# A change to a kernel

A Trainium2 kernel in raw Bass. Each change is traced through the code before it is run; then its result is given, and at the end why.

## The inputs

From the reference program:

~~~python
D_MODEL = 1024
BATCH = 1
SEQ = 512
DEPTH = 1
CHUNK = 64
EPS = 1e-6
FFN_DIM = 2816
GLA_HEADS = 4
GLA_DK = D_MODEL // 2
GLA_DV = D_MODEL
GLA_HK = GLA_DK // GLA_HEADS
GLA_HV = GLA_DV // GLA_HEADS
GLA_GK_RANK = 16
GLA_GATE_NORM = 16.0
SSM_D_INNER = 2 * D_MODEL
SSM_HEADDIM = 64
SSM_HEADS = SSM_D_INNER // SSM_HEADDIM
SSM_GROUPS = 8
SSM_HPG = SSM_HEADS // SSM_GROUPS
SSM_DSTATE = 128
SSM_CONV = 4
SSM_CONV_DIM = SSM_D_INNER + 2 * SSM_GROUPS * SSM_DSTATE
ATT_HEADS = 16
ATT_HD = D_MODEL // ATT_HEADS
ATT_W = ATT_HEADS * ATT_HD
ATT_LEFT_CHUNKS = 8
ATT_MAX_REL = 256
N_BRANCH = 3
IN_SIZES = (GLA_DK, GLA_DK, GLA_DV, GLA_DV, GLA_GK_RANK, SSM_D_INNER, SSM_CONV_DIM, SSM_HEADS, ATT_W, ATT_W, ATT_W, N_BRANCH * D_MODEL)
N_IN = sum(IN_SIZES)
kernel_name = 'hybrid_gla_ssd_chunkattn_macaron'
F32 = jnp.float32
~~~

The reference program's inputs, by name, type and shape:

~~~text
x: float32 [1, 512, 1024]
ffn1_norm: float32 [1, 1024]
ffn1_w_gate: float32 [1, 1024, 2816]
ffn1_w_up: float32 [1, 1024, 2816]
ffn1_w_down: float32 [1, 2816, 1024]
mix_norm: float32 [1, 1024]
w_in: float32 [1, 1024, 15408]
gla_w_gk: float32 [1, 16, 512]
gla_b_gk: float32 [1, 512]
gla_norm: float32 [1, 256]
ssm_conv_w: float32 [1, 4, 4096]
ssm_conv_b: float32 [1, 4096]
ssm_dt_bias: float32 [1, 32]
ssm_A_log: float32 [1, 32]
ssm_D: float32 [1, 32]
ssm_norm: float32 [1, 2048]
attn_rel_bias: float32 [1, 513, 16]
gate_bias: float32 [1, 3072]
w_branch_gla: float32 [1, 1024, 1024]
w_branch_ssm: float32 [1, 2048, 1024]
w_branch_attn: float32 [1, 1024, 1024]
w_out: float32 [1, 1024, 1024]
ffn2_norm: float32 [1, 1024]
ffn2_w_gate: float32 [1, 1024, 2816]
ffn2_w_up: float32 [1, 1024, 2816]
ffn2_w_down: float32 [1, 2816, 1024]
final_norm: float32 [1024]
~~~

## The kernel

This version passes the check below. Parts that the changes do not touch are left out, as marked.

~~~python
from contextlib import ExitStack
import numpy as np
import concourse.bass as bass
from concourse import mybir
F32 = mybir.dt.float32
F32R = mybir.dt.float32r
ALU = mybir.AluOpType
ACT = mybir.ActivationFunctionType
P = 128
T = 512
D = 1024
KT = D // P
FFN = 2816
FT = FFN // P
TT = T // P
CH = 64
NCH = T // CH
HG = 4
# ... lines 19 to 21 left out
NQ = 4
# ... lines 23 to 29 left out
LR_ROWS = 96
# ... lines 31 to 35 left out
N_GLA = N_MERGE1 + 3 * KT
N_ATT = N_GLA + 6 * HG
N_MERGE2 = N_ATT + 6 * NQ
# ... lines 39 to 45 left out
W_GLA = W_MERGE1 + 2 * KT
W_ATT = W_GLA + 6 * HG
W_MERGE2 = W_ATT + 6 * NQ
MERGE2_HEAD = ((0, 0), (0, 1), (0, 2), (1, 0), (1, 1), (1, 2), (0, 3), (1, 3))
# ... lines 50 to 53 left out
class At:
    def __init__(self, k, i=0, per=0):
        self.k, self.i, self.per = k, i, per
    def __add__(self, d):
        return At(self.k + d, self.i, self.per)
    @property
    def value(self):
        return self.k + self.per * self.i if self.per else self.k
    @property
    def slot(self):
        return self.k % RING
    @property
    def turn(self):
        return self.k // RING + ((self.per // RING) * self.i if self.per else 0)
    @property
    def free(self):
        return self.turn + 1
    @property
    def read(self):
        return self.turn + 2
ROUND = {
    "scalar": {
        "conv_begun": 4, "conv_tanh": 4, "x_copied": 1, "b_copied": 1, "decay_exp": 1, "z_tanh": 2,
        "ssm_squares": 4, "ssm_hi": 2,
        "gla_exp": 1, "gla_kt_copied": 1, "gla_r_tanh": 2, "gla_squares": 4, "gla_hi": 2,
        "att_p": 4, "att_pt_a": 4, "att_hi": 2,
    },
    "vector": {
        "conv_const": 1, "group_const": 1, "group_norm": 1, "da_masked": 1, "xdt_ready": 1, "xte_ready": 1, "cb_masked": 1,
# ... lines 83 to 96 stand in the diff
def after(name, r, j=0):
    return PER[name] * (r + 1) + j + 1
def last(name, r):
    return PER[name] * (r + 1) + PER[name] if not isinstance(r, int) or r >= 0 else PER[name]
def build(nc, a, out):
    ctx = ExitStack()
    with ctx:
        def sb(name, shape, dt=F32, stack=None):
            return (stack or ctx).enter_context(nc.sbuf_tensor(name, shape, dt))
# ... lines 106 to 113 left out
        ident = sb("ident", [P, P])
# ... lines 115 to 119 left out
        LR = sb("LR", [LR_ROWS, T], F32R)
        var4 = sb("var4", [P, TT])
        rstd4 = sb("rstd4", [P, TT])
        SC = sb("SC", [P, 24, HS])
        gconv = sb("gconv", [P, 20])
# ... lines 125 to 135 stand in the diff
        sq_pool = sb("sq_pool", [P, T], F32, r)
        sq = sb("sq", [P, 2, T], F32, r)
        diag = sb("diag", [P, TT, P], F32, r)
        HH = sb("HH", [P, FT, T], F32R, r)
        HL = sb("HL", [P, FT, T], F32R, r)
        hid = sb("hid", [P, RING, T], F32, r)
        r.close()
        r = ExitStack()
        SH = sb("SH", [P, 2 * NG, T], F32R, r)
        SL = sb("SL", [P, 2 * NG, T], F32R, r)
        w = ExitStack()
        XT = sb("XT", [P, 2, T], F32, w)
        BT = sb("BT", [P, T], F32, w)
        CT = sb("CT", [P, T], F32, w)
        CV = sb("CV", [P, 2, T], F32, w)
        TH = sb("TH", [P, 2, T], F32, w)
        ZS = sb("ZS", [P, TT, 256], F32, w)
        prep = ExitStack()
        dtv = sb("dtv", [P, T], F32, prep)
        dtw = sb("dtw", [P, 6, P], F32, prep)
        prep.close()
# ... lines 157 to 172 left out
        w = ExitStack()
# ... lines 174 to 183 left out
        w.close()
        AH = sb("AH", [P, KT, T], F32R, r)
        AL = sb("AL", [P, KT, T], F32R, r)
        merged = sb("merged", [P, KT, T], F32, r)
        w = ExitStack()
# ... lines 189 to 194 left out
        QH = sb("QH", [P, T], F32, w)
        KH = sb("KH", [P, T], F32, w)
        KT_ = sb("KT_", [P, T], F32, w)
        w.close()
        w = ExitStack()
# ... lines 200 to 216 stand in the diff
        ML = sb("ML", [P, KT, T], F32R, w)
        w.close()
        r.close()
        G = ctx.enter_context(nc.psum_tensor("G", [P, 3, T], F32))
        I01 = ctx.enter_context(nc.psum_tensor("I01", [P, 2 * T], F32))
        I2 = ctx.enter_context(nc.psum_tensor("I2", [P, T], F32))
        I34 = ctx.enter_context(nc.psum_tensor("I34", [P, 2 * T], F32))
        sems = {}
# ... lines 225 to 246 left out
        bias_landed = [sem(f"bias_landed{s}") for s in range(2)]
        bias_masked = sem("bias_masked")
# ... lines 249 to 252 left out
        def inc(ins, name):
            return ins.then_inc(sems[name], 1)
        HID0, GATE0, RES0 = 2, 1, 2
        def update(c):
            bank, k = c % 2, c // 2 % 2
            return (I01, I34)[c // 4][:, bank * T + k * 256:bank * T + (k + 1) * 256]
        def bc(ap, n):
# ... lines 260 to 265 stand in the diff
            slabs = a["slabs"]
            def load(n):
                sp.dma_start(RAW[:, n.slot:n.slot + 1, :],
                             slabs[bass.ds(n.value, 1)].rearrange("s p c -> p s c")
                             ).then_inc(slab_landed[n.slot], 16)
# ... lines 271 to 288 left out
        def _(pool):
# ... lines 290 to 325 left out
            def ffn(f):
                def tile(ft, t):
                    pool.wait_ge(gate_ready, FT * f + ft + 1)
                    nc.gpsimd.tensor_tensor(hid[:, t, :], hid[:, t, :], rms[:], ALU.mult).then_inc(gate_rms, 1)
# ... lines 330 to 360 left out
            for m in range(POOL_SQUARES):
# ... lines 362 to 364 left out
                dst = sq_pool if m else acc_pool
                nc.gpsimd.tensor_tensor(dst[:], h[:, m, :], h[:, m, :], ALU.mult).then_inc(pool_squared, 1)
                if m:
                    pool.wait_ge(pool_squared, 2 * m)
                    nc.gpsimd.tensor_tensor(acc_pool[:], acc_pool[:], sq_pool[:], ALU.add).then_inc(pool_squared, 1)
            norm(0)
            pool.wait_ge(wgk_landed, 3 * 16)
            nc.gpsimd.tensor_copy(WGK[:], wgk_raw).then_inc(wgk_split, 1)
            pool.wait_ge(wgk_split, 1)
            nc.gpsimd.tensor_tensor(WGK[32:64, :], wgk_raw[32:64, :], WGK[32:64, :].bitcast(F32),
                                    ALU.subtract).then_inc(wgk_split, 1)
# ... lines 376 to 378 left out
            for m in range(KT):
                pool.wait_ge(uh_ready, 16 + m + 1)
                nc.gpsimd.tensor_tensor(UL[:, m, :], ut[:, m % 3, :], UH[:, m, :].bitcast(F32),
                                        ALU.subtract).then_inc(ul_ready, 1)
# ... lines 383 to 393 left out
            for s in range(2):
                nc.gpsimd.memset(bias[0:CH, s, T - CH:T], MASKED).then_inc(bias_masked, 1)
# ... lines 396 to 400 left out
        def _(pe):
            for name, k in ROUND["tensor"].items():
                pe.sem_inc(sems[name], k)
            mm = nc.tensor.matmul
            def need_slab(n):
                pe.wait_ge(split_lo, n.value + 1)
            def blocks(dst, n, k0, k1, RH, RL, begin, end):
# ... lines 408 to 414 left out
            def fm(dst, n, RH, RL):
                need_slab(n)
                blocks(dst, n, 0, KT, RH, RL, True, True).then_inc(slab_done, 1)
# ... lines 418 to 444 left out
            def tm_tile(n, wn, j, thirds=range(3)):
# ... lines 446 to 448 left out
                dst = G[:, (wn + j // 2).slot, (j % 2) * 256:(j % 2 + 1) * 256]
# ... lines 450 to 503 left out
            def half(c):
                return slice(CH * (c % 2), CH * (c % 2) + CH)
# ... lines 506 to 511 left out
            def dt_sums():
# ... lines 513 to 516 left out
                for c in range(NCH):
                    dst = I2[:, 32 * (c // 2):32 * (c // 2) + 32] if c % 2 else \
# ... lines 519 to 569 left out
            def turn_back(src, dst, ready, g, done):
                pe.wait_ge(sems[ready], last(ready, g))
                for f in range(2):
                    for j in range(TT):
                        ins = nc.tensor.transpose(dst[:, f * T + j * P:f * T + (j + 1) * P],
                                                  src[:, j, f * P:(f + 1) * P], ident[:])
                inc(ins, done)
# ... lines 577 to 600 left out
            def output_part(n, wn, k0, k1, RH, RL, begin, end, block0=0):
                for which, (W, R) in enumerate(((WH, RH), (WH, RL), (WL, RH))):
                    for k in range(k0, k1):
                        b = block0 + k - k0
                        ins = mm(G[:, wn.slot, :], W[:, n.slot, b * P:(b + 1) * P], R[:, k, :],
                                 start=begin and which == 0 and k == k0, stop=end and which == 2 and k == k1 - 1)
                if end:
                    ins.then_inc(slab_done, 1)
# ... lines 609 to 650 left out
            for hd in range(HG):
                dst = (I01[:, 0:T], I01[:, T:], I34[:, 0:T], I34[:, T:])[hd]
# ... lines 653 to 662 left out
            def gla_a(hd):
# ... lines 664 to 670 left out
                for j in range(TT):
                    ins = nc.tensor.transpose(I34[:, j * P:(j + 1) * P], KT_[:, j * P:(j + 1) * P], ident[:])
                inc(ins, "gla_kt_turned")
            def gla_u(hd):
# ... lines 675 to 678 left out
                for c in range(4):
                    ins = mm(update(c), KK[half(c), c // 2, :], GV[half(c), c // 2, :],
                             start=True, stop=True)
                inc(ins, "gla_u_done")
                for c in range(4, 7):
                    ins = mm(update(c), KK[half(c), c // 2, :], GV[half(c), c // 2, :],
                             start=True, stop=True)
                inc(ins, "gla_u_done")
            def gla_o(hd):
# ... lines 688 to 690 left out
                for c in range(NCH):
                    j, s = c // 2, half(c)
                    dst = I01[s, j * 256:(j + 1) * 256]
                    mm(dst, GA[s, j, :], GV[s, j, :], start=True, stop=False)
                    ins = mm(dst, QT[:, c * CH:(c + 1) * CH], GS[:, c, :], start=False, stop=True)
                inc(ins, "gla_o_done")
            GLA_KINDS = ("fm", "tm", "fm", "tm")
            project(At(N_GLA), At(W_GLA), GLA_KINDS, {})
            pe.wait_ge(gk_dve, GK_EVICTED)
            for hd in range(HG - 1):
# ... lines 701 to 745 stand in the diff
                for k in range(begin, end):
                    if q == NQ:
                        merge2_piece(k)
                    elif k < 24:
                        n, wn = At(N_ATT + 6 * q + k // 6), At(W_ATT + 6 * q + k // 6)
                        if k % 6 == 0:
                            bank_free(wn)
                        fm_piece(G[:, wn.slot, :], n, UH, UL, k % 6)
                    else:
                        n, wn = At(N_ATT + 6 * q + 4), At(W_ATT + 6 * q + 4)
                        if k == 24:
                            bank_free(wn)
                            bank_free(wn + 1)
                        j, third = divmod(k - 24, 3)
                        tm_tile(n, wn, j, (third,))
            hd = HG - 1
            for begin, end, then in (
                    (0, 6, lambda: gla_a(hd)), (6, 10, lambda: gla_u(hd)), (10, 18, lambda: gla_o(hd)),
                    (18, 28, lambda: turn_back(GO, I34, "gla_o_ready", hd, "gla_turned"))):
                att_pieces(0, begin, end)
                then()
            att_pieces(0, 28, PIECES)
            BRANCH = ((UH, UL), (GH, GL), (UH, UL), (AH, AL))
            def merge2_part(kind, n, wn):
                output(n, wn, *BRANCH[kind])
            def merge2_piece(k):
                kind, n, wn = MERGE2_HEAD[k // 6][1], At(N_MERGE2 + k // 6), At(W_MERGE2 + k // 6)
                if k % 6 == 0:
# ... lines 774 to 793 stand in the diff
                    merge2_part(k % 4, At(N_MERGE2 + 8 + k, i, 12), At(W_MERGE2 + 8 + k, i, 12))
            fm_fresh(I01[:, 0:T], At(N_OUT), 0, (MH, ML, mh_ready, ml_ready))
            for m in range(1, KT):
                pe.wait_ge(h_updated, 8 + m + 1)
                fm(I01[:, (m % 2) * T:(m % 2 + 1) * T], At(N_OUT + m), MH, ML)
# ... lines 799 to 802 left out
        def _(act):
# ... lines 804 to 809 left out
            A = nc.scalar.activation
            def hi(n):
                if isinstance(n.value, int) and n.value >= N_SLABS:
                    return
                act.wait_ge(slab_landed[n.slot], 16 * n.turn + 16)
                if n.k >= RING:
                    act.wait_ge(slab_done, n.value - RING + 1)
                nc.scalar.copy(WH[:, n.slot, :], RAW[:, n.slot, :]).then_inc(split_hi, 1)
            def raw_hi(m, stage):
# ... lines 819 to 823 left out
                A(UH[:, bass.ds(m, 1), :].rearrange("p a t -> p (a t)"), h[:, bass.ds(m, 1), :].rearrange("p a t -> p (a t)"),
                  ACT.Copy, scale=cst[:, bass.ds((C_N1, C_NM, C_N2)[k] + m, 1)]).then_inc(uh_ready, 1)
            def square(m, k, slot, wait=True):
# ... lines 827 to 830 left out
                A(sq[:, slot, :], h[:, bass.ds(m, 1), :].rearrange("p a t -> p (a t)"), ACT.Square).then_inc(squared, 1)
# ... lines 832 to 836 left out
            def ffn(f):
                n0, nd = (N_FFN1, N_DOWN1) if f == 0 else (N_FFN2, N_DOWN2)
                act.preload_act_table_set("silu_and_others")
                def tile(ft, n, t):
# ... lines 841 to 843 left out
                    A(hid[:, t, :], hid[:, t, :], ACT.Silu).then_inc(gate_ready, 1)
# ... lines 845 to 867 left out
            def dt_exp():
                act.wait_ge(dt_dve, DT_ABS)
                A(dtw[:, 2, :], dtw[:, 1, :], ACT.Exp, scale=-1.0).then_inc(dt_act, 1)
                A(minus_a[:], cst[:, C_ALOG:C_ALOG + HS], ACT.Exp).then_inc(dt_act, 1)
            def decay_exps():
                act.wait_ge(dt_pe, 2)
                flat = SC[:].rearrange("p r h -> p (r h)")
                A(flat[:, 12 * HS:16 * HS], I01[:, T:T + 128], ACT.Exp).then_inc(dt_act, 1)
                A(flat[:, 8 * HS:12 * HS], I01[:, T + 128:T + 256], ACT.Exp).then_inc(dt_act, 1)
                for odd, src in enumerate((I01[:, T + 256:T + 384], I2[:, 0:128])):
                    A(SC[:, 16 + odd:24:2, :], src.rearrange("p (c h) -> p c h", h=HS), ACT.Exp).then_inc(dt_act, 1)
            def conv_begin(p, t, n, wn):
# ... lines 880 to 886 left out
                inc(A(CV[:, t % 2, :], XT[:, t, :] if raw else G[:, wn.slot, :], ACT.Identity,
                      bias=gconv[:, 5 * t + 4:5 * t + 5], scale=gconv[:, 5 * t + 3:5 * t + 4]), "conv_begun")
# ... lines 889 to 918 left out
            def evict_hi(src, dstH, k0, scale, turned, g, name):
                act.wait_ge(sems[turned], last(turned, g))
                for f in range(2):
                    inc(A(dstH[:, bass.ds(k0 + f, 1), :].rearrange("p a t -> p (a t)"), src[:, f * T:(f + 1) * T],
                          ACT.Copy, scale=scale[f]), name)
            ssm_norm_cols = [ggrp[:, f:f + 1] for f in range(2)]
            gla_norm_cols = [cst[:, C_GN + f:C_GN + f + 1] for f in range(2)]
            def gate_tanh(wn, slot, n, col):
                act.wait_ge(slab_done, n.value + 1)
                A(gate_th[:, slot, :], G[:, wn.slot, :], ACT.Tanh, bias=half_gate_bias[:, bass.ds(col, 1)],
                  scale=0.5).then_inc(g_free[wn.slot], 1)
# ... lines 930 to 941 left out
            for m in range(KT):
# ... lines 943 to 946 left out
                nc.scalar.copy(UH[:, m, :], ut[:, m % 3, :]).then_inc(uh_ready, 1)
            hi(At(N_SMALL + 5))
            act.wait_ge(half_bias, 1)
            def ssm_first():
# ... lines 951 to 957 left out
                nc.scalar.copy(LR[:], dtv[0:LR_ROWS, :]).then_inc(lr_split, 1)
# ... lines 959 to 989 left out
            for hd in range(HG):
                act.wait_ge(gk_dve, 2 * (hd + 1))
                A(EX[:, hd, :], EX[:, hd, :], ACT.Exp, scale=-1.0).then_inc(gk_act, 1)
                act.wait_ge(gk_act, 2 * hd + 1)
                A(EX[:, hd, :], EX[:, hd, :], ACT.Ln, bias=1.0).then_inc(gk_act, 1)
# ... lines 995 to 1012 left out
            def gla_proj(p, n, wn, inner):
                act.wait_ge(slab_done, n.value + 1)
                act.wait_ge(sems["gla_qt"], last("gla_qt", p - 1))
                nc.scalar.copy(QR[:], G[:, wn.slot, :]).then_inc(g_free[wn.slot], 1)
# ... lines 1017 to 1033 left out
                for s in range(2):
                    inc(A(GTH[:, s, :], G[:, (wn + 4 + s).slot, :], ACT.Tanh, scale=0.5), "gla_r_tanh")
                hi(n + 7)
                hi(n + 8)
                if inner is not None:
                    evict_hi(I34, GH, 2 * inner, gla_norm_cols, "gla_turned", inner, "gla_hi")
            def gla_squares(hd):
                act.wait_ge(sems["gla_o_done"], after("gla_o_done", hd))
                squares(lambda j: I01[:, j * 256:(j + 1) * 256], gla_dump, gss4, "gla_squares", hd)
            for p in range(HG):
                gla_proj(p, At(N_GLA + 6 * p), At(W_GLA + 6 * p), p - 1 if p else None)
            def load_bias(hd):
                s = hd % 2
                if hd >= 2:
                    act.wait_ge(sems["att_scored"], 16 * ((hd - 2) // 4 + 1) + 4 * ((hd - 2) % 4) + 4)
                else:
                    act.wait_ge(bias_masked, s + 1)
                act.dma_start(bias[0:CH, s, 0:T - CH], a["rel"][hd, 0:CH, 0:T - CH]).then_inc(bias_landed[s], 16)
                act.dma_start(bias[CH:P, s, :], a["rel"][hd, CH:P, :]).then_inc(bias_landed[s], 16)
            def att_out(q, t, n, wn):
                act.wait_ge(slab_done, n.value + t + 1)
                par, kind, f = q % 2, t % 2, t // 2
                act.wait_ge(sems["att_pv"], last("att_pv", q - 2) if q >= 2 else PER["att_pv"])
                dst = (AQ, AK)[kind][par][:, f, :]
                if kind == 0:
                    ins = nc.scalar.mul(dst, G[:, (wn + t).slot, :], ATT_SCALE)
                else:
                    ins = nc.scalar.copy(dst, G[:, (wn + t).slot, :])
                ins.then_inc(g_free[(wn + t).slot], 1)
            def att_v(q, n, wn):
# ... lines 1064 to 1084 stand in the diff
            load_bias(1)
            att_out(0, 0, n, wn)
            act.wait_ge(sems["gla_kt_turned"], after("gla_kt_turned", hd))
            inc(nc.scalar.copy(KK[:].rearrange("p j c -> p (j c)"), I34[:, 0:T]), "gla_kt_copied")
            hi(n + 3)
            att_out(0, 1, n, wn)
            hi(n + 4)
            att_out(0, 2, n, wn)
            hi(n + 5)
            gla_squares(hd)
            att_out(0, 3, n, wn)
            hi(n + 6)
            evict_hi(I34, GH, 2 * hd, gla_norm_cols, "gla_turned", hd, "gla_hi")
            att_v(0, n, wn)
            def merge2_part(nt, kind, n, wn, ahead=True):
                if kind in (0, 2):
                    if not isinstance(nt, int) or nt:
                        act.wait_ge(m_final if kind else m_sum, nt)
                    gate_tanh(wn, kind // 2, n, kind * KT + nt)
                if kind == 3:
                    act.wait_ge(m_final, nt + 1)
                    A(MH[:, bass.ds(nt, 1), :].rearrange("p a t -> p (a t)"),
                      merged[:, bass.ds(nt, 1), :].rearrange("p a t -> p (a t)"), ACT.Copy,
# ... lines 1108 to 1134 stand in the diff
            merge2_part(*MERGE2_HEAD[7], At(N_MERGE2 + 7), None)
            with act.Fori(0, 2) as i:
                for k in range(12):
                    merge2_part(3 * i + k // 4 + 2, k % 4, At(N_MERGE2 + 8 + k, i, 12), At(W_MERGE2 + 8 + k, i, 12))
            for m in range(KT):
                raw_hi(m, 3)
                hi(At(N_OUT + m + 3))
# ... lines 1142 to 1145 left out
        def _(dve):
# ... lines 1147 to 1155 left out
            def lo(n):
                if isinstance(n.value, int) and n.value >= N_SLABS:
                    return
                dve.wait_ge(split_hi, n.value + 1)
                V.tensor_tensor(WL[:, n.slot, :], RAW[:, n.slot, :], WH[:, n.slot, :].bitcast(F32),
                                ALU.subtract).then_inc(split_lo, 1)
            def accumulate(m, k, slot):
                dve.wait_ge(squared, 8 * k + m + 1)
                dve.wait_ge(acc_updated, RES0 + 8 * k + m)
                V.tensor_tensor(acc[:], acc[:], sq[:, slot, :], ALU.add).then_inc(acc_updated, 1)
# ... lines 1166 to 1168 left out
            def raw_lo(m, stage):
                dve.wait_ge(uh_ready, 8 * stage + m + 1)
                col = (C_N1, C_NM, None, C_N2)[stage]
                V.scalar_tensor_tensor(tile_of(UL, m), tile_of(h, m), cst[:, bass.ds(col + m, 1)],
                                       tile_of(UH, m).bitcast(F32), ALU.mult, ALU.subtract).then_inc(ul_ready, 1)
            def norm_rms(k):
                dve.wait_ge(norm_sums, k + 1)
                V.tensor_scalar(var4[:], I2[:, 0:TT], 1.0 / D, EPS, ALU.mult, ALU.add).then_inc(norm_var, 1)
# ... lines 1177 to 1179 left out
            def take_rms(k):
                dve.wait_ge(norm_bc, k + 1)
                V.tensor_copy(rms[:], I34[:, 0:T]).then_inc(rms_ready, 1)
                dve.wait_ge(rms_ready, k + 1)
            def residual(m, k, n, bank, scale):
                dve.wait_ge(slab_done, n.value + 1)
                V.scalar_tensor_tensor(tile_of(h, m), I01[:, bank * T:(bank + 1) * T], scale, tile_of(h, m),
                                       ALU.mult, ALU.add).then_inc(h_updated, 1)
            def ffn(f):
                n0, nd = (N_FFN1, N_DOWN1) if f == 0 else (N_FFN2, N_DOWN2)
                def tile(ft, n, t):
# ... lines 1191 to 1195 left out
                    V.tensor_tensor(hid[:, t, :], G[:, n.slot, :], rms[:], ALU.mult).then_inc(gate_scaled, 1)
# ... lines 1197 to 1203 left out
                    V.tensor_tensor(tile_of(HL, ft), hid[:, t, :], tile_of(HH, ft).bitcast(F32),
                                    ALU.subtract).then_inc(hl_ready, 1)
# ... lines 1206 to 1225 left out
            def dt_logits():
                v, size = dtw[:, 0, :], dtw[:, 1, :]
                dve.wait_ge(dt_pe, 1)
                V.tensor_tensor(v.rearrange("p (j h) -> p j h", h=HS),
                                I01[:, 0:128].rearrange("p (j h) -> p j h", h=HS),
                                over_tiles(cst[:, C_DTB:C_DTB + HS]), ALU.add).then_inc(dt_dve, 1)
                dve.wait_ge(dt_dve, 1)
                V.scalar_tensor_tensor(size, v, -1.0, v, ALU.mult, ALU.max).then_inc(dt_dve, 1)
            def dt_reciprocal():
                dve.wait_ge(dt_act, 1)
                V.tensor_scalar(dtw[:, 3, :], dtw[:, 2, :], 2.0, None, ALU.add).then_inc(dt_dve, 1)
                dve.wait_ge(dt_dve, 3)
                V.reciprocal(dtw[:, 5, :], dtw[:, 3, :]).then_inc(dt_dve, 1)
# ... lines 1239 to 1244 left out
            def raw_evict(t, n, wn):
                dve.wait_ge(slab_done, n.value + 1)
                V.tensor_tensor(XT[:, t, :], G[:, wn.slot, :], rms[:], ALU.mult).then_inc(g_free[wn.slot], 1)
            def norm_mixer():
# ... lines 1249 to 1258 left out
                V.tensor_tensor(dtv[:], G[:, 0, :], rms[:], ALU.mult).then_inc(g_free[0], 1)
# ... lines 1260 to 1286 left out
            def conv_taps(p, t, n, wn, taps_back=(1, 2, 3)):
                raw = isinstance(p, int) and t < 2
                cv, src = CV[:, t % 2, :], XT[:, t, :] if raw else G[:, wn.slot, :]
# ... lines 1290 to 1300 left out
            def conv_silu(p, t):
# ... lines 1302 to 1307 left out
                dst = (XT[:, 0, :], XT[:, 1, :], BT[:], CT[:])[t]
# ... lines 1309 to 1372 left out
            def evict_lo(src, dH, dL, k0, scale, hi_name, g, name):
                for f in range(2):
                    dve.wait_ge(sems[hi_name], after(hi_name, g, f))
                    inc(V.scalar_tensor_tensor(tile_of(dL, k0 + f), src[:, f * T:(f + 1) * T], scale[f],
                                               tile_of(dH, k0 + f).bitcast(F32), ALU.mult, ALU.subtract), name)
            def take_output(wn, gate_wn, n, slot, nt):
                dve.wait_ge(g_free[gate_wn.slot], gate_wn.read)
                dve.wait_ge(slab_done, n.value + 1)
                dst = gate_th[:, slot, :] if nt is None else tile_of(merged, nt)
                V.scalar_tensor_tensor(dst, gate_th[:, slot, :], 1.0, G[:, wn.slot, :],
                                       ALU.add, ALU.mult).then_inc(g_free[wn.slot], 1)
            def merge2_part(nt, kind, n, wn, gate_wn):
                if kind in (1, 3):
                    take_output(wn, gate_wn, n, kind // 2, None)
                    dve.wait_ge(g_free[wn.slot], wn.read)
                    if kind == 3:
                        dve.wait_ge(m_sum, nt + 1)
                    V.tensor_tensor(tile_of(merged, nt), tile_of(merged, nt), gate_th[:, kind // 2, :],
                                    ALU.add).then_inc(m_final if kind == 3 else m_sum, 1)
                if kind == 3:
                    dve.wait_ge(mh_ready, nt + 1)
                    V.scalar_tensor_tensor(tile_of(ML, nt), tile_of(merged, nt), 0.5, tile_of(MH, nt).bitcast(F32),
                                           ALU.mult, ALU.subtract).then_inc(ml_ready, 1)
                lo(n + 3)
            def merge2_head(k):
                nt, kind = MERGE2_HEAD[k]
                gate = MERGE2_HEAD.index((nt, kind - kind % 2))
                merge2_part(nt, kind, At(N_MERGE2 + k), At(W_MERGE2 + k), At(W_MERGE2 + gate))
# ... lines 1401 to 1414 left out
            def ssm_first():
# ... lines 1416 to 1428 left out
                V.tensor_tensor(LR[64:LR_ROWS, :], dtv[64:LR_ROWS, :], LR[64:LR_ROWS, :].bitcast(F32),
                                ALU.subtract).then_inc(lr_ready, 1)
# ... lines 1431 to 1480 left out
            for hd in range(HG):
                src = (I01[:, 0:T], I01[:, T:], I34[:, 0:T], I34[:, T:])[hd]
                V.tensor_scalar(BB[:, hd, :], src, cst[:, C_GB + hd:C_GB + hd + 1], None, ALU.add).then_inc(gk_dve, 1)
# ... lines 1484 to 1496 left out
            for hd in range(HG):
                dve.wait_ge(gk_act, 2 * hd + 2)
                V.scalar_tensor_tensor(TB[:, hd % 2, :], BB[:, hd, :], 0.0, EX[:, hd, :], ALU.min,
                                       ALU.subtract).then_inc(gk_dve, 1)
                k += 1
                dve.wait_ge(gk_dve, k)
                V.tensor_tensor_scan(BB[:, hd, :], RM[:], TB[:, hd % 2, :], 0.0, ALU.mult, ALU.add).then_inc(gk_dve, 1)
# ... lines 1504 to 1508 left out
            def gla_proj(p, n, wn, inner):
# ... lines 1510 to 1532 left out
                for s in range(2):
                    dve.wait_ge(sems["gla_r_tanh"], after("gla_r_tanh", p, s))
                    V.scalar_tensor_tensor(GR[:, 2 * s:2 * s + 2, :].rearrange("p j c -> p (j c)"), GTH[:, s, :], 1.0,
                                           G[:, (wn + 4 + s).slot, :], ALU.add,
# ... lines 1537 to 1539 left out
                if inner is not None:
                    evict_lo(I34, GH, GL, 2 * inner, gla_norm_cols, "gla_hi", inner, "gla_lo")
            def gla_a_chain(hd):
                dve.wait_ge(sems["gla_a_done"], after("gla_a_done", hd))
                inc(V.tensor_tensor(GA[:], I2[:, 0:256].rearrange("p (j t) -> p j t", t=CH),
                                    causal[:].unsqueeze(1).to_broadcast([P, TT, CH]), ALU.mult), "gla_a_masked")
                for c in range(7):
# ... lines 1547 to 1550 left out
                    inc(V.scalar_tensor_tensor(GS[:, c + 1, :], GS[:, c, :], EL[:, c:c + 1], u, ALU.mult, ALU.add),
                        "gla_chain")
            def gla_out(hd):
                dve.wait_ge(sems["gla_squares"], last("gla_squares", hd))
                inc(V.tensor_scalar(var4[:], gss4[:], 4.0 / 256, 4 * EPS, ALU.mult, ALU.add), "gla_var")
                dve.wait_ge(sems["gla_rstd"], last("gla_rstd", hd))
                dve.wait_ge(sems["gla_turned"], last("gla_turned", hd - 1))
                for j in range(TT):
                    inc(V.scalar_tensor_tensor(GO[:, j, :], I01[:, j * 256:(j + 1) * 256], rstd4[:, j:j + 1],
# ... lines 1560 to 1597 stand in the diff
            lo(At(N_ATT + 4))
            lo(At(N_ATT + 5))
# ... lines 1600 to 1628 stand in the diff
                for k in range(12):
                    wn = At(W_MERGE2 + 8 + k, i, 12)
                    merge2_part(3 * i + k // 4 + 2, k % 4, At(N_MERGE2 + 8 + k, i, 12), wn, wn + (-(k % 2)))
            clear_acc(2)
# ... lines 1633 to 1640 left out
            for m in range(KT):
                V.scalar_tensor_tensor(h[:, m, :], h[:, m, :], cst[:, C_NF + m:C_NF + m + 1], I34[:, 0:T],
# ... lines 1643 to 1647 left out
P_OFF = {3: 0, 2: 512, 0: 896, 1: 1024}
PT_OFF = {0: 0, 1: 512, 3: 896, 2: 1024}
# ... lines 1650 to 1670 left out
    for at in (0, 32, 64):
# ... lines 1672 to 1735 left out
~~~

## The check

Each version is built for the chip and then run in the instruction-level simulator with its race detector on. The run must end, and the outputs must be finite and agree with the reference within bounds. A version can fail by a data race, a semaphore race, a deadlock, NaN or inf, wrong values, a read of memory that it has not written, or a refusal by the build. The simulator fills memory that was never written with NaN and refuses most reads of bytes that still belong to an earlier tile. The race detector takes semaphore waits and drains, with what follows from them, as order. Queue order serves between TensorE's matmuls and transposes, except in the row-tile case below; on another engine it does not order a compute instruction's write after an earlier compute instruction's read, whatever the distance. It also counts as data races, when nothing orders them, two engines on one PSUM bank and 32-partition quadrant, reads included; two matmuls from different row tiles of one tiling mode into one bank and quadrant; and two Pool instructions in which different Q7 cores both read or both write the same 16 partitions, the cores being counted from each operand's start partition. A wait on an engine's compute instruction covers its earlier compute instructions. Most reads of SBUF or PSUM bytes last written under another tensor's name are refused, padding included.

## Change 1, to the kernel above

~~~diff
--- before.py
+++ after.py
@@ -83,14 +83,14 @@
         "m_ready": 1, "conv_done": 4, "ssm_chain": 13, "ssm_y": 4, "ssm_var": 1, "ssm_scaled": 4, "ssm_lo": 2,
         "gla_t": 2, "gla_qh": 1, "gla_qt": 1, "gla_kh": 1, "gla_a_masked": 1, "gla_chain": 7, "gla_var": 1,
         "gla_o_ready": 4, "gla_lo": 2,
-        "att_scored": 16, "att_neg": 4, "att_recip": 4, "att_pt_b": 8, "att_o": 4, "att_lo": 2,
+        "att_scored": 16, "att_neg": 4, "att_recip": 4, "att_scaled": 16, "att_pt_b": 6, "att_lo": 2,
     },
     "gpsimd": {"xd_ready": 1, "ssm_rstd": 1, "gla_rstd": 1},
     "tensor": {
         "xb_turned": 1, "seg_done": 1, "cb_done": 1, "u_done": 2, "intra_done": 1, "inter_done": 1,
         "ssm_turned": 1,
         "gla_a_done": 1, "gla_kt_turned": 1, "gla_u_done": 2, "gla_o_done": 1, "gla_turned": 1,
-        "att_s": 4, "att_turned": 4, "att_pv": 4, "att_o_turned": 1,
+        "att_s": 2, "att_turned": 4, "att_pv": 2,
     },
 }
 PER = {name: k for sems in ROUND.values() for name, k in sems.items()}
@@ -125,11 +125,16 @@
         ggrp = sb("ggrp", [P, 6])
         gsc = sb("gsc", [P, 24, HPG])
         minus_a = sb("minus_a", [P, HS])
-        ut = sb("ut", [P, 3, T])
+        early = ExitStack()
+        ut = sb("ut", [P, 3, T], F32, early)
         gate_th = ut
         wgk_raw = ut[0:LR_ROWS, 2, :]
-        WGK = sb("WGK", [LR_ROWS, 512], F32R)
-        rms = sb("rms", [P, T])
+        WGK = sb("WGK", [LR_ROWS, 512], F32R, early)
+        rms = sb("rms", [P, T], F32, early)
+        early.close()
+        sb("gates_kept", [P, 2, T])
+        bias = sb("bias", [P, 2, T])
+        AV = [sb("AV0", [P, 2, 256]), None]
         r = ExitStack()
         acc = sb("acc", [P, T], F32, r)
         acc_pool = sb("acc_pool", [P, T], F32, r)
@@ -200,17 +205,16 @@
         AQ, AK = [None, None], [None, None]
         AQ[0] = sb("AQ0", [P, 2, T], F32, w)
         AK[0] = sb("AK0", [P, 2, T], F32, w)
-        AV = sb("AV", [P, TT, 256], F32, w)
-        bias = sb("bias", [P, 2, T], F32, w)
+        AV[1] = sb("AV1", [P, 2, 256], F32, w)
         AQ[1] = sb("AQ1", [P, 2, T], F32, w)
         AK[1] = sb("AK1", [P, 2, T], F32, w)
-        PR = sb("PR", [P, 1280], F32, w)
-        PT = sb("PT", [P, 1280], F32, w)
-        AO = sb("AO", [P, TT, 256], F32, w)
-        mx = sb("mx", [P, TT], F32, w)
-        ngm = sb("ngm", [P, TT], F32, w)
-        rs = sb("rs", [P, TT], F32, w)
-        rc = sb("rc", [P, TT], F32, w)
+        PR = sb("PR", [P, 2, 1280], F32, w)
+        PT = sb("PT", [P, 2, 2 * T], F32, w)
+        PT2 = sb("PT2", [P, 2, 256], F32, w)
+        mx = sb("mx", [P, 2, TT], F32, w)
+        ngm = sb("ngm", [P, 2, TT], F32, w)
+        rs = sb("rs", [P, 2, TT], F32, w)
+        rc = sb("rc", [P, 2, TT], F32, w)
         w.close()
         w = ExitStack()
         MH = sb("MH", [P, KT, T], F32R, w)
@@ -260,6 +264,10 @@
             return ap.unsqueeze(len(ap.shape)).to_broadcast(list(ap.shape) + [n])
         def over_tiles(ap):
             return ap.unsqueeze(1).to_broadcast([P, TT, HS])
+        def head_psum(e, col, width):
+            if col < 2 * T:
+                return (I01, I34)[e][:, col:col + width]
+            return I2[:, 256 * e + col - 2 * T:256 * e + col - 2 * T + width]
         block = ctx.enter_context(nc.Block())
         @block.sync
         def _(sp):
@@ -701,45 +709,44 @@
                 project(At(N_GLA + 6 * (hd + 1)), At(W_GLA + 6 * (hd + 1)), GLA_KINDS, {
                     0: lambda: gla_a(hd), 1: lambda: gla_u(hd), 4: lambda: gla_o(hd),
                     8: lambda: turn_back(GO, I34, "gla_o_ready", hd, "gla_turned")})
-            def att_s(q, e):
-                f, s, par = e // 2, slice(CH * (e % 2), CH * (e % 2) + CH), q % 2
-                if e == 0:
+            def att_s(q, f):
+                par = q % 2
+                if f == 0:
                     for t in range(4):
                         bank_read(At(W_ATT + 6 * q + t))
                     if q == 0:
                         pe.wait_ge(sems["gla_lo"], last("gla_lo", HG - 1))
-                pe.wait_ge(sems["att_o"], after("att_o", q, e - 1))
-                for i in (3, 2, 0, 1):
-                    dst = {3: I01[:, 0:512], 2: I01[:, 512:896], 0: I01[:, 896:1024], 1: I2[:, 0:256]}[i]
-                    ins = mm(dst, AQ[par][s, f, i * P:(i + 1) * P], AK[par][s, f, 0:(i + 1) * P],
-                             start=True, stop=True)
+                pe.wait_ge(sems["att_lo"], after("att_lo", q, f - 1))
+                for e, i in ((1, 1), (0, 3), (1, 3), (0, 2), (1, 2), (0, 1), (1, 0), (0, 0)):
+                    s = half(e)
+                    ins = mm(head_psum(e, P_OFF[i], (i + 1) * P), AQ[par][s, f, i * P:(i + 1) * P],
+                             AK[par][s, f, 0:(i + 1) * P], start=True, stop=True)
                 inc(ins, "att_s")
-            def att_turn(q, e):
-                pe.wait_ge(sems["att_p"], after("att_p", q, e))
-                if q == 0 and e == 0:
-                    pass
-                elif e == 0:
-                    pe.wait_ge(sems["att_lo"], last("att_lo", q - 1))
-                else:
-                    pe.wait_ge(sems["att_pt_b"], after("att_pt_b", q, 2 * (e - 1) + 1))
-                    pe.wait_ge(sems["att_pt_a"], after("att_pt_a", q, e - 1))
-                for i in range(TT):
-                    for b in range(i + 1):
-                        col = PT_OFF[b] + (i - b) * P
-                        dst = I34[:, col:col + P] if b != 2 else I2[:, 256 + (i - b) * P:256 + (i - b + 1) * P]
-                        ins = nc.tensor.transpose(dst, PR[:, P_OFF[i] + b * P:P_OFF[i] + (b + 1) * P], ident[:])
+            def turn_blocks(e, blocks):
+                for b in blocks:
+                    for i in range(b, TT):
+                        ins = nc.tensor.transpose(head_psum(e, PT_OFF[b] + (i - b) * P, P),
+                                                  PR[:, e, P_OFF[i] + b * P:P_OFF[i] + (b + 1) * P], ident[:])
+                return ins
+            def att_turn(q, f, e):
+                pe.wait_ge(sems["att_scaled"], 16 * (q + 1) + 8 * f + 4 * e + 4)
+                ins = turn_blocks(e, (0, 1, 3))
+                if e == 1:
+                    turn_blocks(0, (2,))
+                    ins = turn_blocks(1, (2,))
                 inc(ins, "att_turned")
-            def att_pv(q, e):
-                if e == 0:
+            def att_pv(q, f):
+                if f == 0:
                     for t in (4, 5):
                         bank_read(At(W_ATT + 6 * q + t))
-                pe.wait_ge(sems["att_pt_a"], after("att_pt_a", q, e))
-                pe.wait_ge(sems["att_pt_b"], after("att_pt_b", q, 2 * e + 1))
-                for i in range(TT):
-                    for b in range(i + 1):
-                        col = PT_OFF[b] + (i - b) * P
-                        ins = mm(I01[:, i * CH:(i + 1) * CH], PT[:, col:col + P], AV[:, b, e * CH:(e + 1) * CH],
-                                 start=b == 0, stop=b == i)
+                pe.wait_ge(sems["att_pt_a"], after("att_pt_a", q, 2 * f + 1))
+                pe.wait_ge(sems["att_pt_b"], after("att_pt_b", q, 3 * f + 2))
+                for b in range(TT):
+                    for e in range(2):
+                        src = PT2[:, e, :] if b == 2 else PT[:, e, PT_OFF[b]:PT_OFF[b] + (TT - b) * P]
+                        hd = 2 * f + e
+                        ins = mm(I01[half(e), b * P:T], AV[b // 2][:, b % 2, hd * CH:(hd + 1) * CH], src,
+                                 start=b == 0, stop=b == TT - 1)
                 inc(ins, "att_pv")
             PIECES = 36
             def att_pieces(q, begin, end):
@@ -774,20 +781,22 @@
                     bank_free(wn)
                 fm_piece(G[:, wn.slot, :], n, *BRANCH[kind], k % 6)
             for q in range(NQ):
-                for e in range(4):
-                    att_s(q, e)
-                    att_pieces(q + 1, 9 * e, 9 * e + 6)
-                    att_turn(q, e)
-                    att_pieces(q + 1, 9 * e + 6, 9 * e + 8)
-                    att_pv(q, e)
-                    att_pieces(q + 1, 9 * e + 8, 9 * e + 9)
-                turn_back(AO, I34, "att_o", q, "att_o_turned")
+                for f in range(2):
+                    k = 18 * f
+                    att_s(q, f)
+                    att_pieces(q + 1, k, k + 8)
+                    att_turn(q, f, 0)
+                    att_pieces(q + 1, k + 8, k + 11)
+                    att_turn(q, f, 1)
+                    att_pieces(q + 1, k + 11, k + 14)
+                    att_pv(q, f)
+                    att_pieces(q + 1, k + 14, k + 18)
             n, wn = At(N_MERGE2 + 6), At(W_MERGE2 + 6)
             bank_free(wn)
             need_slab(n)
-            output_part(n, wn, 0, KT - 2, AH, AL, True, False)
+            output_part(n, wn, 0, KT - 1, AH, AL, True, False)
             pe.wait_ge(sems["att_lo"], last("att_lo", NQ - 1))
-            output_part(n, wn, KT - 2, KT, AH, AL, False, True, KT - 2)
+            output_part(n, wn, KT - 1, KT, AH, AL, False, True, KT - 1)
             merge2_part(MERGE2_HEAD[7][1], n + 1, wn + 1)
             with pe.Fori(0, 2) as i:
                 for k in range(12):
@@ -1064,21 +1073,24 @@
                 act.wait_ge(slab_done, n.value + 6)
                 act.wait_ge(sems["att_pv"], last("att_pv", q - 1))
                 for s in range(2):
-                    nc.scalar.copy(AV[:, 2 * s:2 * s + 2, :].rearrange("p j c -> p (j c)"),
+                    nc.scalar.copy(AV[s][:].rearrange("p j c -> p (j c)"),
                                    G[:, (wn + 4 + s).slot, :]).then_inc(g_free[(wn + 4 + s).slot], 1)
                 hi(n + 7)
                 hi(n + 8)
-            def att_exp(q, e):
-                act.wait_ge(sems["att_neg"], after("att_neg", q, e))
+            def att_exp(q, f, e):
+                act.wait_ge(sems["att_neg"], after("att_neg", q, 2 * f + e))
                 for i in range(TT):
                     o = P_OFF[i]
-                    ins = A(PR[:, o:o + (i + 1) * P], PR[:, o:o + (i + 1) * P], ACT.Exp, bias=ngm[:, i:i + 1],
-                            accum_out=rs[:, i:i + 1])
+                    ins = A(PR[:, e, o:o + (i + 1) * P], PR[:, e, o:o + (i + 1) * P], ACT.Exp, bias=ngm[:, e, i:i + 1],
+                            accum_out=rs[:, e, i:i + 1])
                 inc(ins, "att_p")
-            def att_pt(q, e):
-                act.wait_ge(sems["att_turned"], after("att_turned", q, e))
-                act.wait_ge(sems["att_pv"], after("att_pv", q, e - 1))
-                inc(nc.scalar.copy(PT[:, 0:T], I34[:, 0:T]), "att_pt_a")
+            def att_pt(q, f, e):
+                act.wait_ge(sems["att_turned"], after("att_turned", q, 2 * f + e))
+                act.wait_ge(sems["att_pv"], after("att_pv", q, f - 1))
+                inc(nc.scalar.copy(PT[:, e, 0:T], (I01, I34)[e][:, 0:T]), "att_pt_a")
+            def att_hi(q, f):
+                act.wait_ge(sems["att_pv"], after("att_pv", q, f))
+                inc(nc.scalar.copy(AH[:, 2 * q + f, :], I01[:, 0:T]), "att_hi")
             hd = HG - 1
             n, wn = At(N_ATT), At(W_ATT)
             load_bias(0)
@@ -1108,27 +1120,33 @@
                       scale=0.5).then_inc(mh_ready, 1)
                 if ahead:
                     hi(n + 3)
+            def att_ahead(q, t):
+                n, wn = At(N_ATT + 6 * (q + 1)), At(W_ATT + 6 * (q + 1))
+                if q + 1 < NQ:
+                    att_out(q + 1, t, n, wn)
+                    hi(n + t + 3)
+                else:
+                    merge2_part(*MERGE2_HEAD[t], At(N_MERGE2 + t), At(W_MERGE2 + t))
             for q in range(NQ):
-                n, wn = At(N_ATT + 6 * (q + 1)), At(W_ATT + 6 * (q + 1))
-                for e in range(4):
-                    att_exp(q, e)
-                    if 4 * q + e + 2 < 16:
-                        load_bias(4 * q + e + 2)
-                    if q + 1 < NQ:
-                        att_out(q + 1, e, n, wn)
-                        if e == 2:
-                            hi(n + 5)
-                    att_pt(q, e)
-                    if q + 1 < NQ:
-                        if e != 2:
-                            hi(n + e + 3)
+                for f in range(2):
+                    for e in range(2):
+                        att_exp(q, f, e)
+                    for e in range(2):
+                        if 4 * q + 2 * f + e + 2 < 16:
+                            load_bias(4 * q + 2 * f + e + 2)
+                    att_ahead(q, 3 * f)
+                    for e in range(2):
+                        att_pt(q, f, e)
+                    if f == 0:
+                        att_ahead(q, 1)
+                        att_hi(q, 0)
+                        att_ahead(q, 2)
+                    elif q + 1 < NQ:
+                        att_hi(q, 1)
+                        att_v(q + 1, At(N_ATT + 6 * (q + 1)), At(W_ATT + 6 * (q + 1)))
                     else:
-                        merge2_part(*MERGE2_HEAD[e], At(N_MERGE2 + e), At(W_MERGE2 + e))
-                if q + 1 < NQ:
-                    att_v(q + 1, n, wn)
-                else:
-                    merge2_part(*MERGE2_HEAD[4], At(N_MERGE2 + 4), At(W_MERGE2 + 4))
-                evict_hi(I34, AH, 2 * q, (1.0, 1.0), "att_o_turned", q, "att_hi")
+                        att_ahead(q, 4)
+                        att_hi(q, 1)
             hi(At(N_MERGE2 + 8))
             merge2_part(*MERGE2_HEAD[6], At(N_MERGE2 + 6), None)
             merge2_part(*MERGE2_HEAD[5], At(N_MERGE2 + 5), At(W_MERGE2 + 5), False)
@@ -1560,38 +1578,43 @@
                                                GR[:, j, :], ALU.mult, ALU.mult), "gla_o_ready")
             for p in range(HG):
                 gla_proj(p, At(N_GLA + 6 * p), At(W_GLA + 6 * p), p - 1 if p else None)
-            def att_score(q, e):
-                hd = 4 * q + e
-                s = hd % 2
-                dve.wait_ge(sems["att_s"], after("att_s", q, e))
-                dve.wait_ge(bias_landed[s], 32 * (hd // 2 + 1))
-                dve.wait_ge(bias_masked, s + 1)
-                dve.wait_ge(sems["att_turned"], after("att_turned", q, e - 1))
-                for k, i in enumerate((3, 2, 0, 1)):
-                    src = {3: I01[:, 0:512], 2: I01[:, 512:896], 0: I01[:, 896:1024], 1: I2[:, 0:256]}[i]
+            def att_score(q, f, e):
+                hd = 4 * q + 2 * f + e
+                dve.wait_ge(sems["att_s"], after("att_s", q, f))
+                dve.wait_ge(bias_landed[e], 32 * (hd // 2 + 1))
+                dve.wait_ge(bias_masked, e + 1)
+                dve.wait_ge(sems["att_turned"], after("att_turned", q, 2 * f + e - 2))
+                for i in (3, 2, 0, 1):
                     o, wd = P_OFF[i], (i + 1) * P
-                    inc(V.tensor_tensor_reduce(out=PR[:, o:o + wd], in0=src, in1=bias[:, s, T - wd:T], scale=1.0,
-                                               scalar=-3.0e38, op0=ALU.add, op1=ALU.max,
-                                               accum_out=mx[:, i:i + 1]), "att_scored")
-                dve.wait_ge(sems["att_scored"], 16 * (q + 1) + 4 * e + 4)
-                dve.wait_ge(sems["att_p"], after("att_p", q, e - 1))
-                inc(V.tensor_scalar(ngm[:], mx[:], -1.0, None, ALU.mult), "att_neg")
-            def att_pt(q, e):
-                dve.wait_ge(sems["att_p"], after("att_p", q, e))
-                dve.wait_ge(sems["att_o"], after("att_o", q, e - 1))
-                inc(V.reciprocal(rc[:], rs[:]), "att_recip")
-                dve.wait_ge(sems["att_turned"], after("att_turned", q, e))
-                dve.wait_ge(sems["att_pv"], after("att_pv", q, e - 1))
-                inc(V.tensor_copy(PT[:, T:2 * T], I34[:, T:2 * T]), "att_pt_b")
-                inc(V.tensor_copy(PT[:, 2 * T:2 * T + 256], I2[:, 256:512]), "att_pt_b")
-            def att_out(q, e):
-                dve.wait_ge(sems["att_recip"], after("att_recip", q, e))
-                if e == 0:
-                    dve.wait_ge(sems["att_o_turned"], last("att_o_turned", q - 1))
-                dve.wait_ge(sems["att_pv"], after("att_pv", q, e))
-                inc(V.tensor_tensor(AO[:, :, e * CH:(e + 1) * CH],
-                                    I01[:, 0:256].rearrange("p (j c) -> p j c", c=CH), bc(rc[:], CH), ALU.mult),
-                    "att_o")
+                    inc(V.tensor_tensor_reduce(out=PR[:, e, o:o + wd], in0=head_psum(e, o, wd), in1=bias[:, e, T - wd:T],
+                                               scale=1.0, scalar=-3.0e38, op0=ALU.add, op1=ALU.max,
+                                               accum_out=mx[:, e, i:i + 1]), "att_scored")
+                dve.wait_ge(sems["att_scored"], 16 * (q + 1) + 8 * f + 4 * e + 4)
+                dve.wait_ge(sems["att_p"], after("att_p", q, 2 * f + e - 2))
+                inc(V.tensor_scalar(ngm[:, e, :], mx[:, e, :], -1.0, None, ALU.mult), "att_neg")
+            def att_scale(q, f, e):
+                dve.wait_ge(sems["att_p"], after("att_p", q, 2 * f + e))
+                inc(V.reciprocal(rc[:, e, :], rs[:, e, :]), "att_recip")
+                dve.wait_ge(sems["att_recip"], after("att_recip", q, 2 * f + e))
+                for i in range(TT):
+                    o, wd = P_OFF[i], (i + 1) * P
+                    inc(V.tensor_scalar(PR[:, e, o:o + wd], PR[:, e, o:o + wd], rc[:, e, i:i + 1], None, ALU.mult),
+                        "att_scaled")
+            def att_pt(q, f, e):
+                dve.wait_ge(sems["att_turned"], after("att_turned", q, 2 * f + e))
+                dve.wait_ge(sems["att_pv"], after("att_pv", q, f - 1))
+                inc(V.tensor_copy(PT[:, e, T:2 * T], (I01, I34)[e][:, T:2 * T]), "att_pt_b")
+                if e == 1:
+                    inc(V.tensor_copy(PT2[:].rearrange("p e c -> p (e c)"), I2[:]), "att_pt_b")
+            def att_lo(q, f):
+                dve.wait_ge(sems["att_hi"], after("att_hi", q, f))
+                inc(V.tensor_tensor(AL[:, 2 * q + f, :], I01[:, 0:T], AH[:, 2 * q + f, :].bitcast(F32), ALU.subtract),
+                    "att_lo")
+            def att_ahead(q, t):
+                if q + 1 < NQ:
+                    lo(At(N_ATT + 6 * (q + 1) + t + 3))
+                else:
+                    merge2_head(t)
             hd = HG - 1
             lo(At(N_ATT + 3))
             gla_a_chain(hd)
@@ -1600,29 +1623,27 @@
             gla_out(hd)
             lo(At(N_ATT + 6))
             evict_lo(I34, GH, GL, 2 * hd, gla_norm_cols, "gla_hi", hd, "gla_lo")
-            lo(At(N_ATT + 7))
-            lo(At(N_ATT + 8))
             for q in range(NQ):
                 n = At(N_ATT + 6 * (q + 1))
-                for e in range(4):
-                    att_score(q, e)
-                    if q and e == 0:
-                        evict_lo(I34, AH, AL, 2 * q - 2, (1.0, 1.0), "att_hi", q - 1, "att_lo")
-                    if q + 1 < NQ and e == 2:
-                        lo(n + 5)
-                    att_pt(q, e)
-                    if q + 1 < NQ:
-                        if e != 2:
-                            lo(n + e + 3)
+                for f in range(2):
+                    att_score(q, f, 0)
+                    if f == 0:
+                        lo(n + 1)
                     else:
-                        merge2_head(e)
-                    att_out(q, e)
-                if q + 1 < NQ:
-                    lo(n + 7)
-                    lo(n + 8)
-                else:
-                    merge2_head(4)
-            evict_lo(I34, AH, AL, 2 * NQ - 2, (1.0, 1.0), "att_hi", NQ - 1, "att_lo")
+                        att_ahead(q, 2)
+                    att_score(q, f, 1)
+                    if f == 0:
+                        lo(n + 2)
+                    att_scale(q, f, 0)
+                    att_scale(q, f, 1)
+                    att_pt(q, f, 0)
+                    att_ahead(q, 3 * f)
+                    att_pt(q, f, 1)
+                    if f == 0:
+                        att_ahead(q, 1)
+                    elif q + 1 == NQ:
+                        att_ahead(q, 4)
+                    att_lo(q, f)
             for k in range(5, 8):
                 merge2_head(k)
             with dve.Fori(0, 2) as i:
~~~

### Trace

1. Hunks in order.
- ROUND: `att_scaled` 16 added; `att_pt_b` 8→6, `att_s` 4→2, `att_pv` 4→2; `att_o`, `att_o_turned` removed.
- `ut`, `WGK`, `rms` move to a stack `early` that is closed; `gates_kept` [P,2,T], `bias` [P,2,T], `AV0` [P,2,256] are allocated after it.
- `AV1`, `PR` [P,2,1280], `PT` [P,2,1024], `PT2`, doubled `mx/ngm/rs/rc`; `AO` removed.
- `head_psum(e, col, width)`: I01 for e=0, I34 for e=1, I2 halves for col ≥ 1024.
- PE: `att_s`, `att_turn`, `att_pv` work on head pairs; PV is written transposed into `I01[half(e), b*P:T]`.
- PE loop: new piece ranges; `output_part` split at KT-1.
- ACT: `att_v`, `att_exp`, `att_pt`, new `att_hi`; new loop with `att_ahead`.
- DVE: `att_score`, `att_scale`, `att_pt`, `att_lo`, `att_ahead`; new loop.

2. Aliasing, bytes per partition, if the freed space is reused from its base. Old: `ut` 0-6144, `WGK` 6144-8192, `rms` 8192-10240. New: `gates_kept` 0-4096, `bias` 4096-8192, `AV0` 8192-10240. Slots 0 and 1 of `gate_th` sit under the unused `gates_kept`; merge2 uses `kind // 2`, 0 or 1, so its reads stay under the name `ut`. `bias[:,0]` overlays `ut[:,2]` (`wgk_raw`, the `m % 3` slot); `bias[:,1]` overlays `WGK`; `AV0` overlays `rms`. Persistent space is unchanged; the attention stack goes from about 38 KiB to about 38 KiB (16384+2048+10240+8192+2048+128 = 39040 against 16384+4096+4096+5120+5120+4096+64 = 38976). The region total cannot be formed.

3. Is `rms` read after `AV0` is written? FFN2 reads `rms` after `take_rms` rewrites all of it, so the name is renewed. That write follows `norm_bc` from PE, after the PV matmuls in PE order. The last mixer reads (`raw_evict`, `norm_mixer`) are DVE instructions ahead of `gla_*` signals; `att_v` follows ACT's wait on `gla_turned`, which follows `gla_o_ready` on DVE. Ordered.

4. Are the writes of `bias` ordered after the old readers? The Pool memset `bias[0:CH, s, T-CH:T]` now hits `ut[:,2]` and `WGK`. Pool's own earlier read `ut[:, m % 3, :]` and PE's reads of `WGK` need a wait before it; the waits in lines 383-393 are left out. The old `bias` also overlaid earlier stacks (SSM and GLA work areas), so what that wait covers cannot be read here. The DMAs wait `bias_masked` and sit on ACT after the GLA projections. Open on unseen lines.

5. `att_s` banks and row tiles. K is 64, so e=0 is row tile 0 and e=1 row tile 64. Destinations in order: (1,1) col 1024 → `I2[:,256:512]`; (0,3) I01 bank 0; (1,3) I34 bank 0; (0,2) I01 512:896, bank 1; (1,2) I34 bank 1; (0,1) `I2[:,0:256]`; (1,0) I34 896:1024; (0,0) I01 896:1024. I2 is [P,512] fp32, one 2 KiB bank. Both outputs have M=128, all four quadrants. So (1,1) from row tile 64 and (0,1) from row tile 0 write one bank and quadrant.

6. Does anything order those two? No wait stands inside the loop; only `inc(ins, "att_s")` follows the last matmul. Four matmuls lie between them, but the check says queue order serves TensorE "except in the row-tile case below", and counts two matmuls from different row tiles of one tiling mode into one bank and quadrant as a race. The Trainium skill, "PSUM — Partial Sum Buffer", states that different row tiles may not touch one bank at once and software must synchronise them. All eight matmuls share the tiling mode (K=64, M=128), with no full-array instruction between. The old loop used a single `s` per call, with a wait on `att_o` between heads. Disjoint columns do not help, as the rule goes by bank. The conflict arises at q=0, f=0, on every schedule.

7. Semaphore bases. `after(name,r,j) = PER*(r+1)+j+1`, with PER pre-incremented. `att_s(0,0)` waits `after("att_lo",0,-1)` = 2, the initial value. `att_s(0,1)` waits 3, the first `att_lo`. `att_s(3,1)` waits 9, the seventh. That covers ACT's `att_hi` read of I01 (att_lo waits on it), PV (att_hi waits on it), and the PT copies PV waited for. Counts per q: `att_pt_b` 3 per f = 6, `att_scaled` 8 per f = 16, `att_pt_a` 4, `att_hi` 2; all match ROUND.

8. `att_turn(q,f,0)` waits `att_scaled` 16+4 = 20 at (0,0): `att_scale(0,0,0)` done, which on DVE follows both `att_score` calls, so all score reads of I01, I34, I2 are covered. `att_turn` e=1 waits 24 and writes I34 and I2 (b=2: PT_OFF 1024, 256 wide). Meanwhile ACT copies `I01[:,0:T]` (bank 0) and DVE `I01[:,T:2T]` (bank 1): separate banks from PE and each other. For e=1, ACT reads I34 bank 0, DVE I34 bank 1 and I2. Clean.

9. `att_pv` waits `att_pt_a` 4+1+1 = 6 and `att_pt_b` 6+2+1 = 9 at (0,0), all copies. K=128; e picks column tiles at partitions 0 and 64, different quadrants of I01 bank 0, so each `start=True` clears only its own bits. b=0 writes 0:512; b=1..3 add onto subsets. Widths: b=1 src 512:896 (384), b=3 896:1024 (128), b=2 `PT2` (256), matching `b*P:T`. `att_hi` then `att_lo` read bank 0 in turn through `att_hi`.

10. `PR` reuse: `att_score(q,f,e)` waits `att_turned` index 2f+e-2. For e=0 that is the previous pair's e=0 turn, yet block b=2 of e=0 is read in the e=1 turn. The wait on `att_s`, a later PE instruction, covers it. `rc` is rewritten in the next pair after `att_s`, hence after the turn that waited `att_scaled`. `rs` rewrite follows `att_neg`, a later DVE instruction than the reciprocal.

11. `load_bias(hd)` waits `att_scored` 16*(…)+4*((hd-2)%4)+4; increments run in head order, 4 each, so hd=2 waits 20, head 0 scored. `bias_landed[e]` 32*(hd//2+1) agrees.

12. Slab order, q<3. ACT: hi(n+3), (n+4), (n+5), (n+6), then `att_v` (n+7, n+8). DVE: lo(n+1), (n+2), (n+3), (n+4), (n+5), (n+6); consecutive. PE pieces 0-7 need slabs n, n+1; lo(n+1) follows `att_score(q,0,0)`, after `att_s`. Pieces 11-13 need n+2, given before the scales. Piece 18 needs lo(n+3), issued before `att_lo(q,0)`. `att_ahead(q,2)` on ACT needs slab n+2 done (piece 17), ahead of `att_s(q,1)`. Piece 24 needs G slots of tiles 1 and 2 freed, both done in f=0. Tile 3 is taken at f=1 after piece 23. No cycle found. `att_v` waits `att_pv` last(q-1) for its own index, the previous group's final PV, which precedes in PE order.

13. Weighing. The counts, PSUM reader splits and PV accumulation close. The `bias` aliasing rests on unseen waits and is only possible. The printed `att_s` loop puts row tiles 0 and 64 into the I2 bank with no wait, from the first pair on; the residual doubt is how the detector treats the four matmuls between them. The forecast is a data race in `att_s`.

Verdict before the run: it fails with a data race (chance of passing: 36 in 100).

### Result

The version failed with a data race.

~~~text
PsumBankConflict: PSUM bank conflict (core 0): PE WRITE(I2) and the earlier PE WRITE(I2) both use PSUM bank 5, partitions 0-31, and nothing orders them: the earlier instruction is PE instruction #5693 and engine PE is only synchronized with PE instructions through #5628. PSUM collision: two Tensor Engine matmuls from different row tiles (stationary operands at SBUF partitions 64 and 0, tiling mode 64x128) write the same PSUM bank quadrant (partitions 0-127 and 0-127) without ordering. The PE array runs different row tiles of one tiling mode concurrently; on trn2 this is NRT error 1004 (PSUM_COLLISION) at 4 or more fp32 columns per matmul and silently wrong sums at 1-2 columns.
Prior Instruction I-3328 :  PE Matmult wait:S[att_lo]>=2 out=[dt.float32@I2_set+256:[[512, 128], [1, 256]]] in=[dt.float32@AK0_set+65536:[[1024, 64], [1, 256]], dt.float32@AQ0_set+65664:[[1024, 64], [1, 128]]] start_tensor_calc=True stop_tensor_calc=True tile_size=(64, 128) tile_position=(64, 0) 
Current Instruction I-3333 :  PE Matmult out=[dt.float32@I2_set:[[512, 128], [1, 256]]] in=[dt.float32@AK0_set:[[1024, 64], [1, 256]], dt.float32@AQ0_set+128:[[1024, 64], [1, 128]]] start_tensor_calc=True stop_tensor_calc=True tile_size=(64, 128) tile_position=(0, 0) 
~~~

## Trying a fix

Step 6 of the trace found this fault. PE instruction #5693, `(0, 1)` from row tile 0, follows `(1, 1)` from row tile 64 into `I2`, bank 5, unordered. A repair can supply a completion wait between them; one extra `att_s` signal does so, keeping the paired loop.

~~~diff
--- before.py
+++ after.py
@@ -91,5 +91,5 @@
         "ssm_turned": 1,
         "gla_a_done": 1, "gla_kt_turned": 1, "gla_u_done": 2, "gla_o_done": 1, "gla_turned": 1,
-        "att_s": 2, "att_turned": 4, "att_pv": 2,
+        "att_s": 4, "att_turned": 4, "att_pv": 2,
     },
 }
@@ -720,6 +720,10 @@
                 for e, i in ((1, 1), (0, 3), (1, 3), (0, 2), (1, 2), (0, 1), (1, 0), (0, 0)):
                     s = half(e)
+                    if (e, i) == (0, 1):
+                        pe.wait_ge(sems["att_s"], after("att_s", q, 2 * f))
                     ins = mm(head_psum(e, P_OFF[i], (i + 1) * P), AQ[par][s, f, i * P:(i + 1) * P],
                              AK[par][s, f, 0:(i + 1) * P], start=True, stop=True)
+                    if (e, i) == (1, 1):
+                        inc(ins, "att_s")
                 inc(ins, "att_s")
             def turn_blocks(e, blocks):
@@ -1581,5 +1585,5 @@
             def att_score(q, f, e):
                 hd = 4 * q + 2 * f + e
-                dve.wait_ge(sems["att_s"], after("att_s", q, f))
+                dve.wait_ge(sems["att_s"], after("att_s", q, 2 * f + 1))
                 dve.wait_ge(bias_landed[e], 32 * (hd // 2 + 1))
                 dve.wait_ge(bias_masked, e + 1)
~~~

The wait before `(0, 1)` needs the completion of `(1, 1)`, already issued, so it cannot deadlock. Each round now gives four `att_s` increments, matching the new `ROUND` entry, and `att_score` waits for index `2 * f + 1`, the last matmul of its pair. I01 and I34 each receive one row tile only. The remaining risk is a second fault behind the first, above all the relocated `bias`, `AV0` and `WGK` overlays, whose memset waits stand in left-out lines. Chance of passing: 77 in 100.

The patched version passed the check.

The run confirms the added `att_s` signal; the patched version was not run on a chip. The patch cures the fault and gives up only the overlap of `(0, 1)` and the matmuls after it with `(1, 1)`. The cause's "PE instruction #5693, `(0, 1)`" is false: the message gives #5693 to "the earlier instruction", `(1, 1)`. In the forecast, no memset writes `AV0`; the copy in `att_v` does.

## Why change 1 failed

The deciding rule is in the message and in the Trainium skill, "PSUM — Partial Sum Buffer": different row tiles of one tiling mode may not write one bank and quadrant at once, and software must synchronise them. In the old kernel each `att_s` call used one `s`, with the `att_o` wait between heads.

The hazard is real on trn2: when the two overlap, 256 columns give error 1004. Whether they overlap with four matmuls between was not run.

The trace in hindsight. The forecast before the run was right. Steps 5 and 6 decided it, and they hold. One detail of step 12 is false: piece 11 still belongs to slab n+1 (`11 // 6` = 1), and only pieces 12 and 13 of that range need n+2; this does not change its conclusion. The result settles the doubt of step 13: four matmuls between the pair give no order. Step 4 rested on left-out lines, and step 3 partly did; step 2 assumed that freed space is reused from its base. The patched version keeps the same `bias` and `AV0` placement and the same stack sizes, so the check accepts them; that settles nothing about the chip.

To carry over. When a change interleaves matmuls whose operands start at different SBUF partitions (different row tiles), map every output to its PSUM bank and quadrant. Two matmuls from different row tiles of one tiling mode that write one bank and quadrant need a wait or a drain between them that covers the completion of the first. The signal may come from the first matmul or from a later compute instruction of the same engine, or follow from waits through another engine. Disjoint columns and a few matmuls in between give no order.
